# A change to a kernel

A Trainium2 kernel in raw Bass. Each change is traced through the code before it is run; then its result is given, and at the end why.

## The inputs

From the reference program:

~~~python
D_MODEL = 2048
BATCH = 1
SEQ = 512
DEPTH = 1
DEC_BATCH = 8
DEC_SEQ = 8
PAST_LEN = 2048
PAGE_SIZE = 128
ATT_WIDTH = D_MODEL // 2
SSM_WIDTH = D_MODEL - ATT_WIDTH
HEAD_DIM = 128
N_ATT_HEADS = ATT_WIDTH // HEAD_DIM
SSM_GROUP = 16
N_SSM_GROUPS = SSM_WIDTH // SSM_GROUP
SSM_STATE = 64
D_FF = 4 * D_MODEL
Q_BLOCK = 128
ALPHA = (2 * DEPTH) ** 0.25
BETA = (8 * DEPTH) ** -0.25
LN_EPS = 1e-5
N_MOD = 6
IN_COLS = 3 * ATT_WIDTH + N_ATT_HEADS + SSM_WIDTH
SCALE = HEAD_DIM ** -0.5
FORGET_BIAS_LO = 2.0
FORGET_BIAS_HI = 10.0
kernel_name = "fox_s5_parallel_heads_deepnorm_adaln_step"
~~~

The reference program's inputs, by name, type and shape:

~~~text
x_prompt: float32 [1, 512, 2048]
x_sample: float32 [8, 8, 2048]
c_prompt: float32 [1, 2048]
c_sample: float32 [8, 2048]
cache_k: float32 [1, 160, 128, 8, 128]
cache_v: float32 [1, 160, 128, 8, 128]
cache_logf: float32 [1, 160, 128, 8]
state_ssm_re: float32 [1, 8, 64, 64]
state_ssm_im: float32 [1, 8, 64, 64]
page_table: int32 [8, 16]
w_ada: float32 [1, 2048, 12288]
b_ada: float32 [1, 12288]
w_in: float32 [1, 2048, 4104]
b_f: float32 [1, 8]
w_o: float32 [1, 2048, 2048]
a_re: float32 [1, 64, 64]
a_im: float32 [1, 64, 64]
log_dt: float32 [1, 64]
b_re: float32 [1, 64, 64, 16]
b_im: float32 [1, 64, 64, 16]
c_re: float32 [1, 64, 16, 64]
c_im: float32 [1, 64, 16, 64]
d_skip: float32 [1, 64, 16]
w_glu: float32 [1, 64, 16, 32]
b_glu: float32 [1, 64, 32]
ln1_g: float32 [1, 2048]
ln1_b: float32 [1, 2048]
w_up: float32 [1, 2048, 8192]
w_down: float32 [1, 8192, 2048]
ln2_g: float32 [1, 2048]
ln2_b: float32 [1, 2048]
~~~

## The kernel

This version passes the check below. Parts that the changes do not touch are left out, as marked.

~~~python
import math
from contextlib import ExitStack
import concourse.bass as bass
from concourse import mybir
ALU = mybir.AluOpType
ACT = mybir.ActivationFunctionType
AX = mybir.AxisListType
F32 = mybir.dt.float32
F32R = mybir.dt.float32r
I32 = mybir.dt.int32
P = 128
D = 2048
KC = D // P
SEQ = 512
NB = 8
# ... lines 16 to 26 left out
GC = 16
NST = 64
T = 8
NCH = SEQ // T
NJ = NCH + NB
GP = G // 2
FF = 4 * D
NMOD = 6
# ... lines 35 to 47 left out
GK = 2
CW = 512
# ... lines 50 to 59 left out
        return (2 if (c % 2 == 0) == (c < 12) or c < 8 else 5) + t
    return t - 3
def program(nc, a, o):
    with ExitStack() as ctx:
        base = 16512
        end = 229368
        def at(name, shape, off, dt=F32):
            n = 4
            for s in shape[1:]:
                n *= s
            assert base + off + n <= end, (name, base + off + n, end)
            return nc.alloc_sbuf_tensor_at(name, shape, dt, offset=base + off)
        REUSED = {"page0": ("ada_full0", 176), "page1": ("ada_full1", 176), "page2": ("ada_full2", 176),
                  "page3": ("adb_full0", 864), "page4": ("c_raw", 256), "page5": ("c_in", 32),
                  "page6": ("bada_in", 16), "page7": ("adb_full1", 848), "page8": ("bf_in", 48),
                  "page9": ("U_in", 128), "page10": ("prm_in", 160), "page11": ("bt_in", 32),
                  "kt_a": ("ada_g", 24), "kt_v": ("ada_m", 24), "kturn_d": ("ada_t", 24),
                  "page_used": ("ada_used", 192), "s_cp": ("p_exp", 32), "s_mx": ("p_mx", 32),
                  "s_done": ("p_s", 32), "n_acc": ("p_acc", 8), "n_ev": ("p_n", 32), "mx": ("lf_w", 1),
                  "d_const": ("hsel", 1), "totl": ("lf_e", 1), "offs": ("f_acc", 1), "D": ("lg", 1),
                  "D_out": ("v_out", 64), "exp": ("p_T", 32), "pt_t": ("p_t", 32), "pt_ev": ("kout", 8),
                  "o_n": ("kturn", 8), "o_T": ("tokT", 3), "o_ev": ("lfT", 1), "z2": ("lfo", 1),
                  "mix_hi": ("X_re", 16), "mix_lo": ("X_im", 16), "mix_lo_v": ("silu", 1), "x1": ("X_t", 16), "r_hi": ("X_T", 16),
                  "r_lo": ("s_acc", 16), "r_sq": ("S_ev", 16), "y_row": ("y_acc", 16), "y_out": ("gelu", 16),
                  "y_acc2": ("glu", 16), "qz0": ("gain", 1), "qz": ("powers", 1), "draw0": ("bb", 1),
# ... lines 85 to 91 stand in the diff
            return REUSED[name][1] if name in REUSED else 0
        def S(name):
            if name in REUSED:
                name = REUSED[name][0]
            if name not in sems:
                sems[name] = ctx.enter_context(nc.semaphore(name))
            return sems[name]
        pos = [0]
        def const(name, shape, dt=F32):
            n = 4
            for s in shape[1:]:
                n *= s
            t = at(name, shape, pos[0], dt)
            pos[0] += -(-n // 32) * 32
            return t
        W0 = 20224
        ident = const("ident", [P, P])
        diag = const("diag", [P, P])
        scT = const("scT", [P, KC, 32])
        later = const("later", [P, P])
        modT = const("modT", [P, NMOD * KC, 1 + NB])
        badaT = const("badaT", [P, NMOD * KC])
        ones = const("ones", [1, P])
        stats = const("stats", [P, 4, 6])
        FIN0 = pos[0]
# ... lines 117 to 128 left out
        assert pos[0] <= W0, pos[0]
        SL = GK * CW * 4
        raw = [at(f"raw{i}", [P, GK, CW], W0 + i * SL) for i in range(NR)]
        whi = [at(f"whi{i}", [P, GK, CW], W0 + (NR + i) * SL, F32R) for i in range(NW)]
        wlo = [at(f"wlo{i}", [P, GK, CW], W0 + (NR + NW + i) * SL, F32R) for i in range(NW)]
        adr = [at(f"adr{i}", [P, GK, CW], W0 + (NR + 2 * NW + i) * SL) for i in range(3)]
# ... lines 135 to 139 left out
        ps = [ctx.enter_context(nc.psum_tensor(f"ps{i}", [P, 512], F32)) for i in range(8)]
# ... lines 141 to 174 left out
        NGC = KC // GK
# ... lines 176 to 204 left out
        def pe_chunk(e, c, g0, gl0, kinds, nk, hi, lo, sm, free, after=None, need=None, close=True, end=None,
                     tiles=range(TILES), where=bank):
            for gi in range(nk // GK if end is None else end):
                e.wait_ge(S("w_lo"), g0 + gi + 1)
                hw, lw = whi[(gl0 + gi) % NW], wlo[(gl0 + gi) % NW]
                for k2 in range(GK):
                    k = gi * GK + k2
                    for t in tiles:
# ... lines 213 to 218 left out
                        if t < NT and kinds == "w":
                            n = slice(t * P, t * P + P)
                            nc.tensor.matmul(acc[:, :], hw[:, k2, n], hi[:, k, :], start=st, stop=False)
                            nc.tensor.matmul(acc[:, :], hw[:, k2, n], lo[:, k, :], start=False, stop=False)
                            mm = nc.tensor.matmul(acc[:, :], lw[:, k2, n], hi[:, k, :], start=False, stop=en)
                        elif t < NT:
                            n = slice(t * P, t * P + P)
                            nc.tensor.matmul(acc[:, :], hi[:, k, n], hw[:, k2, :], start=st, stop=False)
                            nc.tensor.matmul(acc[:, :], lo[:, k, n], hw[:, k2, :], start=False, stop=False)
                            mm = nc.tensor.matmul(acc[:, :], hi[:, k, n], lw[:, k2, :], start=False, stop=en)
                        else:
                            nc.tensor.matmul(acc[:, :], sm[:, k, :], hw[:, k2, :], start=st, stop=False)
                            mm = nc.tensor.matmul(acc[:, :], sm[:, k, :], lw[:, k2, :], start=False, stop=en)
                        if t == tiles[-1] and k2 == GK - 1:
# ... lines 233 to 237 left out
        def norm_dve(e, own, name, src, t, wait, rnd=0, dst=None, st=None):
# ... lines 239 to 297 left out
        def modulate(e, own, j):
            if j == 0:
                e.wait_ge(S("a_val"), NGR - 2)
            for k in range(4 * j, 4 * j + 4):
                nc.vector.tensor_scalar(xv[:, k, :], xv[:, k, :], modT[:, KC + k, 0:1], modT[:, k, 0:1], ALU.mult,
# ... lines 303 to 308 left out
            sc = modT[:, KC + 4 * j:KC + 4 * j + 4, 1:1 + NB].unsqueeze(3).to_broadcast(shape)
            sh = modT[:, ks, 1:1 + NB].unsqueeze(3).to_broadcast(shape)
# ... lines 311 to 330 left out
        def turn_rows(e, own, name, shift):
            for i, (t, q) in enumerate(GROUPS):
# ... lines 333 to 339 left out
                sc = modT[:, (shift + 1) * KC + 8 * q:(shift + 1) * KC + 8 * q + 8, 1:1 + NB]
                sh = modT[:, shift * KC + 8 * q:shift * KC + 8 * q + 8, 1:1 + NB]
# ... lines 342 to 345 left out
        def turn_cols(e, name, i, shift):
# ... lines 347 to 350 left out
            for b in range(4):
                k = 4 * q + b
                ins = nc.scalar.activation(
                    val2[i % 2][:, b * P:b * P + P], ps[turn_bank(i)][:, b * P:b * P + P], ACT.Identity,
                    scale=modT[:, (shift + 1) * KC + k, 0:1], bias=modT[:, shift * KC + k, 0:1])
# ... lines 356 to 372 left out
        ADA = NMOD * D // CW
        ADA1 = 2 * D // CW
        GATES = [2, 5]
        ADA_FULL = [f"ada_full{i}" for i in range(3)] + [f"adb_full{i}" for i in range(3)]
        ADB0 = [16 * len(range(3 + i, ADA1 * KC // GK, 6)) for i in range(3)]
        ORD = list(range(12)) + list(range(20, 24)) + list(range(12, 20))
        NGP = 48
        def ada_src(n, q):
            return wada[q * GK * P:(q + 1) * GK * P, n * CW:n * CW + CW].rearrange("(k p) n -> p k n", p=P)
        ADA2 = ADA1 + NGP // 4
        def gate_index(p):
            m = ORD[p]
            return 4 * GATES.index(m // 4) + m % 4 if m // 4 in GATES else None
        def ada_events(x):
            n, ph = ADA1 + x // 4, x % 4
            if ADA1 < n <= ADA2 and ph == 2:
                return "turn", n - 1
            if ADA1 < n <= ADA2 and ph == 3 and gate_index(n - 1) is not None:
                return "gate", n - 1
            return None
        def ada_ready(e):
            e.wait_ge(S("ada_g"), ADA2)
            e.wait_ge(S("ada_m"), ADA2)
# ... lines 396 to 398 left out
        def gate_dma(e, ev):
# ... lines 400 to 403 left out
            q = ORD[m] % 4
# ... lines 405 to 411 left out
        def ada_evac(e, own, ev):
            kind, m = ev
            i = gate_index(m)
            if kind == "turn":
                e.wait_ge(S("ada_t"), m + 1)
                x = 4 * ORD[m]
                m4 = modT[:, x:x + 4, :]
                own(nc.vector.tensor_reduce(
                    m4, ps[7][:, :].rearrange("p (b j i) -> p b i j", b=4, j=4)[:, :, 0:9, :], AX.X, ALU.add))
                nc.vector.tensor_tensor(m4, m4, badaT[:, x:x + 4].unsqueeze(2).to_broadcast([P, 4, 9]),
                                        ALU.add).then_inc(S("ada_m"), 1)
# ... lines 423 to 427 left out
        def ada_event_pe(e, ev):
            kind, m = ev
            i = gate_index(m)
            if kind == "turn":
                e.wait_ge(S("ada_g"), m + 1)
                e.wait_ge(S("ada_m"), m)
                done = sum(1 for k in range(ADA1, m) if gate_index(k) is not None)
# ... lines 435 to 440 left out
            e.wait_ge(S("ada_m"), m + 1)
            for b in range(4):
                mm = nc.tensor.transpose(ps[7][0:1 + NB, b * P:b * P + P], modT[:, 4 * ORD[m] + b, :], ident[:, :])
            mm.then_inc(S("gate_acc"), 1)
        def ada_slot(e, x):
            n, ph = ADA1 + x // 4, x % 4
            if ph == 0 and ADA1 + 2 <= n < ADA2:
                e.wait_ge(S("ada_g"), n - 1)
            if x == 4:
                e.wait_ge(S("lg"), 1)
            for q in (2 * ph, 2 * ph + 1) if x < NGP else ():
                g = (n - ADA1) * NGC + q
                e.wait_ge(S(f"adb_full{g % 3}"), ADB0[g % 3] + 16 * (g // 3) + 16)
                for k2 in range(GK):
                    k = q * GK + k2
                    j = k % 4
                    mm = nc.tensor.matmul(ps[5 + n % 2][32 * j:32 * j + 32, :], scT[:, k, :], adr[g % 3][:, k2, :],
                                          start=k < 4, stop=k >= KC - 4)
                mm.then_inc(S("ada_used"), 1)
# ... lines 460 to 474 left out
        NGT = len(PJ) * NGC
# ... lines 476 to 511 left out
        def p_pool(e):
# ... lines 513 to 536 left out
            for t in range(NT):
                e.wait_ge(S("kout"), 2 * t + 2)
                e.dma_start(o["k_prompt"][0, 0, t * P:t * P + P].rearrange("s h d -> s (h d)"),
                            kout[t][:, :]).then_inc(S(f"k_out{t % 2}"), 16)
# ... lines 541 to 557 left out
            e.wait_ge(S("cc"), 2)
            for i in range(2):
                done = ("Y_re", "Y_im")[i]
                for k in range(2):
# ... lines 562 to 565 left out
                    cr, ci = (cc[:, x, gs, :].unsqueeze(2).to_broadcast(sh) for x in (0, 1))
# ... lines 567 to 571 left out
        def p_pe(e):
# ... lines 573 to 627 left out
            def values(h):
# ... lines 629 to 631 left out
                else:
                    e.wait_ge(S("cc"), h + 1)
# ... lines 634 to 693 left out
        def p_act(e):
# ... lines 695 to 708 left out
            def shares(h):
                for i in range(NT):
# ... lines 711 to 713 left out
                    nc.scalar.activation(w, w, ACT.Identity, scale=prc[:, n:n + 1]).then_inc(S("p_n"), 1)
# ... lines 715 to 723 left out
            for h in range(H):
# ... lines 725 to 732 left out
                if h == 0:
                    for i in range(2):
# ... lines 735 to 737 left out
                        nc.scalar.activation(cc[:, i], cT, ACT.Copy, scale=(1.0, -1.0)[i]).then_inc(S("cc"), 1)
                if h == H - 1:
                    e.wait_ge(S("powers"), 1)
                    nc.scalar.activation(ps[3][:, :], PR[:, :, :, :].rearrange("p i g t -> p (i g t)"), ACT.Copy).then_inc(
                        S("prp"), 1)
# ... lines 743 to 768 left out
        Hst = at("Hst", [P, NCH + 1, 2, GP], R0 + 16384)
        bb = at("bb", [P, 2, GP, GC], W0 + 111104)
        bt = at("bt", [P, 2, GP, GC], W0 + 40960)
        cc = at("cc", [P, 2, GP, GC], W0 + 115200)
        Mb = [at(f"Mb{i}", [P, 8, P], R0 + 33280 + 4096 * i) for i in range(3)]
        P9 = at("P9", [P, T + 1, 2, GP], R0 + 49664)
        PR = at("PR", [P, 2, GP, T], R0 + 56064)
        hs = at("hs", [P, 2, NB, GP], R0 + 47616)
        prm = at("prm", [P, 16, GP], R0 + 51968)
        rt = at("rt", [P, 2, 2, GP], R0 + 54016)
        prmr = at("prmr", [GP, 2, P], R0 + 54528)
        h0 = at("h0", [P, 2, NB, GP], R0 + 45568)
        bgi = at("bgi", [8, 2, 8, GC], R0 + 58112)
        bgT = at("bgT", [P, 2, 8], R0 + 59392)
        d32 = at("d32", [32, GP], R0 + 59776)
        d32i = at("d32i", [GP, 32], R0 + 59904)
        ldi = at("ldi", [1, G], R0 + 60032)
        eye16 = at("eye16", [32, GC], R0 + 60288)
        dT = at("dT", [32, GC], R0 + 60352)
        L16 = at("L16", [P, 2, GP], R0 + 60416)
        h0r = at("h0r", [P, 2, 2, P], R0 + 16384)
        hout = at("hout", [P, 2, 3, P], W0 + 118784)
        zr = at("zr", [P, 8, T, NJ], R0 + 16384)
        XP = 4
        GLN = T * NJ // 2
# ... lines 794 to 803 stand in the diff
        K_PART = {1: ADA2 + 1, 5: ADA2 + 2}
# ... lines 805 to 823 stand in the diff
            e.wait_ge(S("ada_g"), p + 1)
            e.wait_ge(S("ada_m"), p)
# ... lines 826 to 832 stand in the diff
            e.wait_ge(S("ada_used"), NGC * (p + 1))
            nc.scalar.activation(gparw[p % 2][:, :], ps[4 + p % 2][:, :], ACT.Copy).then_inc(S("ada_g"), 1)
        def adw_mod(e, p):
# ... lines 836 to 842 stand in the diff
            e.wait_ge(S("p_o"), H)
            e.wait_ge(S("tok_ev"), 2)
            e.wait_ge(S("k_out0"), 32)
            e.wait_ge(S("k_out1"), 32)
            e.wait_ge(S("lf_out"), 32)
            e.wait_ge(S("usb_out"), 128)
            e.wait_ge(S("ust_out"), 128)
            e.wait_ge(S("v_out"), 64)
        def s_sp(e):
            p_done(e)
            for g in range(GW, GW + 3):
                adw_load(e, g)
            for i, n in enumerate(["state_ssm_re", "state_ssm_im"]):
                for k in range(2):
                    e.dma_start(h0r[:, i, k, :], a[n][0, 4 * k:4 * k + 4].rearrange(
                        "b (gp r) n -> (b gp) (r n)", r=2)).then_inc(S("prm_in"), 16)
            for g in range(GW + 3, GW + 8):
                adw_load(e, g)
# ... lines 861 to 873 stand in the diff
                    e.dma_start(zs_d[256 * q:256 * q + 256].rearrange("(g e) t j -> t e g j", e=GC)[t],
                                Z[t * GC:t * GC + GC, 16 * q:16 * q + 16, :]).then_inc(S("z_out"), 16)
            def z_load(q):
                e.wait_ge(S("z_out"), 128 * q + 128)
                e.wait_ge(S("y_acc"), 4 * q + 4)
                e.dma_start(zg[:, 2 * q:2 * q + 2, :], zs_d[256 * q:256 * q + 256].rearrange(
                    "(k f) t j -> f k (t j)", f=P)).then_inc(S("zg_in"), 16)
            for b in range(8):
                if b >= 3:
                    e.wait_ge(S("y_acc"), 2 * (b - 2))
                if b == 6:
                    z_load(0)
                for s in range(T):
                    w = (T - 1 - s) * GC
                    e.dma_start(Mb[b % 3][s * GC:s * GC + GC, :, :],
                                kpad_d[8 * b:8 * b + 8, :, w:w + P].rearrange("g c w -> c g w")).then_inc(
                        S(f"M_in{b % 3}"), 16)
                if b == 2:
                    e.wait_ge(S("wbd0"), 1)
                    for r in range(8):
                        for i in range(2):
                            e.dma_start(wbd[r * GC:r * GC + GC, :, i, r * GC:r * GC + GC],
                                        a["w_glu"][0][:, :, i * GC:(i + 1) * GC].rearrange(
                                            "(k r) c e -> r c k e", r=8)[r]).then_inc(S("wbd"), 16)
                if b == 4:
# ... lines 899 to 920 left out
        def s_pe(e):
# ... lines 922 to 947 left out
            for b in range(NX):
                if b + 1 < NX:
                    turn(b + 1)
                inputs(b)
                if b >= 2:
                    adw_pe(e, GW + b - 2)
                if b in X_TURN:
                    adw_turn(e, X_TURN[b])
            e.wait_ge(S("prm_in"), 160)
            for i in range(2):
                for k in range(2):
                    mm = nc.tensor.transpose(ps[2][:, (2 * i + k) * P:(2 * i + k + 1) * P], h0r[:, i, k, :], ident[:, :])
            mm.then_inc(S("prm_T"), 1)
            e.wait_ge(S("Kbd"), 1)
            e.wait_ge(S("s_prm"), 1)
            e.wait_ge(S("Y_re"), 2)
            e.wait_ge(S("Y_im"), 2)
            for b in range(8):
                if b >= 2:
                    e.wait_ge(S("K_ev"), b - 1)
                for q in range(4):
                    gp = 4 * b + q
                    acc = ps[6 + b % 2]
                    nc.tensor.matmul(acc[0:32, q * P:q * P + P], Kbd[:, 0, gp, :], Y[0][:, gp, 0:T, :], start=True,
                                     stop=False)
                    nc.tensor.matmul(acc[0:32, q * P:q * P + GC], dd[:, gp, :], eye16[:, :], start=False, stop=False,
                                     skip_group_check=True)
# ... lines 975 to 989 stand in the diff
                    for k in range(2):
                        nc.tensor.transpose(ps[0][:, (2 * i + k) * P:(2 * i + k + 1) * P],
                                            hs[:, i, 4 * k:4 * k + 4, :].rearrange("p b g -> p (b g)"), ident[:, :])
                    mm = nc.tensor.transpose(ps[1][0:GP, i * P:i * P + P], Hst[:, NCH, i, :], ident[:, :])
                mm.then_inc(S("h_T"), 1)
            e.wait_ge(S("Hd"), 2)
            e.wait_ge(S("S_ev"), NX)
            def outputs(b):
                e.wait_ge(S(f"M_in{b % 3}"), 128 * (b // 3) + 128)
                if b >= 2:
                    e.wait_ge(S("gelu"), 2 * b - 2)
                for q in range(4):
                    gp = 4 * b + q
                    acc = [ps[2 + 2 * (b % 2) + r][:, q * NJ:q * NJ + NJ] for r in range(2)]
                    for r in range(2):
                        nc.tensor.matmul(acc[r], Mb[b % 3][:, 2 * q + r, :], U[:, 2 * gp + r, :], start=True,
                                         stop=False)
                    for i in range(2):
                        for r in range(2):
                            rp = slice(r * 64, r * 64 + 64)
                            mm = nc.tensor.matmul(acc[r], Y[i][rp, gp, 1:T + 1, :], Hd[rp, i, gp, :], start=False,
                                                  stop=i == 1)
                            if q == 3 and i == 1:
                                mm.then_inc(S("y_acc"), 1)
# ... lines 1014 to 1019 stand in the diff
                    k, half = n // 2, n % 2
                    if n >= 2:
                        e.wait_ge(S("glu"), n - 1)
                    for i in range(2):
                        mm = nc.tensor.matmul(ps[6 * (n % 2) + i][:, 0:GLN], wbd[:, k, i, :],
                                              zg[:, k, half * GLN:half * GLN + GLN], start=True, stop=True)
                    mm.then_inc(S("glu_acc"), 1)
            for b in range(8):
# ... lines 1028 to 1033 stand in the diff
                    nc.tensor.matmul(ps[1][:, 0:H], later[:, :], totl[:, :], start=True, stop=True).then_inc(
                        S("offs"), 1)
                if b % 2 == 1 and b >= 3:
                    gates(b // 2 - 1)
            gates(3)
        def s_pool(e):
            own = owns["pool"]
            p_done(e)
            e.dma_start(pageid[:, :], a["page_table"].rearrange("b (k o) -> (b k) o", o=1)).then_inc(S("pageid"), 16)
            e.dma_start(pages[:, :], a["page_table"].rearrange("(o b) k -> o (b k)", o=1)).then_inc(S("pages_in"), 16)
            nc.gpsimd.memset(zt[:, :, :], 0.0).then_inc(S("zt"), 1)
            nc.gpsimd.memset(Kbd[:, :, :, :], 0.0).then_inc(S("Kbd0"), 1)
            e.wait_ge(S("K_acc"), 8)
            e.wait_ge(S("s_acc"), NX)
            nc.gpsimd.memset(wbd[:, :, :, :], 0.0).then_inc(S("wbd0"), 1)
            e.wait_ge(S("pageid"), 16)
# ... lines 1050 to 1055 stand in the diff
            e.wait_ge(S("D_out"), B("D_out") + 16)
            e.wait_ge(S("y_acc"), 16)
            bias(e, 0)
        def x_part(e, own, b):
            gs = slice(2 * b, 2 * b + 2)
            sh = [P, 2, T, GC]
            side = b < XP
            tab = ps[3][:, :].rearrange("p (i g t) -> p i g t", i=2, g=GP) if side else PR
            pr, pi = (tab[:, k, gs, :].unsqueeze(3).to_broadcast(sh) for k in (0, 1))
            mid = [ps[2][:, i * 256:i * 256 + 256].rearrange("p (q t c) -> p q t c", q=2, t=T) if side else
                   (xtmp, xtmp2)[i][:, :, :, :] for i in (0, 1)]
            br, bi = (bb[:, k, gs, :].unsqueeze(2).to_broadcast(sh) for k in (0, 1))
            xr_, xi_ = (Xn[b % 2][:, i, :, :, :] for i in (0, 1))
            if b >= 2:
                e.wait_ge(S("X_t"), b - 1)
            if b:
                e.wait_ge(S("X_im"), b)
            nc.vector.tensor_tensor(xr_, pr, br, ALU.mult)
            nc.vector.tensor_tensor(mid[0], pi, bi, ALU.mult)
            nc.vector.tensor_tensor(xi_, pr, bi, ALU.mult)
            own(nc.vector.tensor_tensor(mid[1], pi, br, ALU.mult))
            nc.vector.tensor_tensor(xr_, xr_, mid[0], ALU.subtract).then_inc(S("X_re"), 1)
            nc.vector.tensor_tensor(xi_, xi_, mid[1], ALU.add).then_inc(S("X_im"), 1)
        def series(own, p, x, inv):
            own(nc.vector.tensor_scalar(p, x, 1.0 / inv[0], None, ALU.mult))
# ... lines 1081 to 1096 left out
        V = nc.vector
# ... lines 1098 to 1157 left out
        def s_dve(e):
            own = owns["dve"]
            V = nc.vector
            V.tensor_reduce(selj[:, :], ident[:, :].rearrange("p (j i) -> p i j", j=4), AX.X, ALU.add).then_inc(
                S("selj"), 1)
            e.wait_ge(S("bb"), 1)
            e.wait_ge(S("prp"), B("prp") + 1)
# ... lines 1165 to 1191 left out
            own(V.tensor_tensor(L16[:, 1], rt[:, 0, 1], rt[:, 1, 0], ALU.add))
            HC = NCH // 2
            ev, od = (Sj[:, 0:NCH].rearrange("p (a b) i g -> p a b i g", b=2)[:, :, b] for b in (0, 1))
            full = [P, HC, GP]
            f8r, f8i = (P9[:, T, i, :].unsqueeze(1).to_broadcast(full) for i in (0, 1))
            tmp = Hst[:, 33:33 + HC]
            for i in (0, 1):
                ins = V.tensor_tensor(tmp[:, :, i], ev[:, :, i], f8r, ALU.mult)
            own(ins)
            own(V.tensor_tensor(od, od, tmp, ALU.add))
            for i in (0, 1):
                ins = V.tensor_tensor(tmp[:, :, i], ev[:, :, 1 - i], f8i, ALU.mult)
            own(ins)
            V.tensor_tensor(od[:, :, 0], od[:, :, 0], tmp[:, :, 0], ALU.subtract)
            own(V.tensor_tensor(od[:, :, 1], od[:, :, 1], tmp[:, :, 1], ALU.add))
            l16r, l16i = (L16[:, i].unsqueeze(1).to_broadcast(sh) for i in (0, 1))
            for j in range(0, NCH, 2):
                V.tensor_tensor(rt[:, 0], Hst[:, j], l16r, ALU.mult)
                own(V.tensor_tensor(rt[:, 1], Hst[:, j], l16i, ALU.mult))
                own(V.tensor_tensor(rt[:, 0], rt[:, 0], Sj[:, j + 1], ALU.add))
                V.tensor_tensor(Hst[:, j + 2, 0], rt[:, 0, 0], rt[:, 1, 1], ALU.subtract)
                own(V.tensor_tensor(Hst[:, j + 2, 1], rt[:, 0, 1], rt[:, 1, 0], ALU.add))
            e.wait_ge(S("K_acc"), 8)
            e.wait_ge(S("k_out"), 32)
# ... lines 1216 to 1225 stand in the diff
            V.tensor_copy(Hd[:, 0, :, 0:NCH], Hst[:, 0:NCH, 0, :].rearrange("p j g -> p g j")).then_inc(S("Hd"), 1)
            l8r, l8i = (P9[:, T, i, :].unsqueeze(1).to_broadcast([P, NB, GP]) for i in (0, 1))
            for i in range(2):
                own(V.tensor_tensor(hs[:, i], h0[:, i], l8r, ALU.mult))
            own(V.tensor_tensor(hs[:, 0], hs[:, 0], Sj[:, NCH:NJ, 0, :], ALU.add))
            own(V.tensor_tensor(hs[:, 1], hs[:, 1], Sj[:, NCH:NJ, 1, :], ALU.add))
            hw = prm[:, 0:8, :]
            own(V.tensor_tensor(hw, h0[:, 1], l8i, ALU.mult))
            own(V.tensor_tensor(hs[:, 0], hs[:, 0], hw, ALU.subtract))
            own(V.tensor_tensor(hw, h0[:, 0], l8i, ALU.mult))
            V.tensor_tensor(hs[:, 1], hs[:, 1], hw, ALU.add).then_inc(S("hs"), 1)
            e.wait_ge(S("h_T"), 1)
            e.wait_ge(S("X_im"), NX)
            V.tensor_copy(hout[:, :, 0:2, :], ps[0][:, :].rearrange("p (i k n) -> p i k n", i=2, k=2)).then_inc(
                S("h_out"), 1)
            V.tensor_copy(hout[0:GP, :, 2, :], ps[1][0:GP, 0:2 * P].rearrange("p (i n) -> p i n", i=2)).then_inc(
                S("h_out"), 2)
            e.wait_ge(S("lf_in"), 16)
            e.wait_ge(S("one"), 1)
            for h in range(H):
                own(V.tensor_tensor_scan(pre[:, h, :], one[:, :], lfr[:, :, h], 0.0, ALU.mult, ALU.add))
            V.tensor_copy(totl[:, :], pre[:, :, PAGE - 1]).then_inc(S("totl"), 1)
            e.wait_ge(S("offs"), B("offs") + 1)
            own(V.tensor_copy(offs[:, :], ps[1][:, 0:H]))
# ... lines 1250 to 1259 left out
        def s_act(e):
# ... lines 1261 to 1263 left out
                    e.wait_ge(S("Y_re"), 2)
                    e.wait_ge(S("Y_im"), 2)
                e.wait_ge(S("s_acc"), b + 1)
                nc.scalar.activation(Sj[:, :, :, 2 * b:2 * b + 2].rearrange("p j i q -> p q i j"),
                                     ps[b % 2][:, 0:4 * NJ].rearrange("p (q i j) -> p q i j", q=2, i=2),
                                     ACT.Copy).then_inc(S("S_ev"), 1)
            for b in range(NX):
                e.wait_ge(S("X_t"), b + 1)
                if b >= 2:
                    e.wait_ge(S("s_acc"), b - 1)
                nc.scalar.activation(XT[b % 2][:, :, :], ps[6 + b % 2][:, :].rearrange("p (q n) -> p q n", q=4),
                                     ACT.Copy).then_inc(S("X_T"), 1)
                if b:
                    state_inputs(b - 1)
                if b in X_PART:
                    adw_part(e, X_PART[b])
                if b in X_MOD:
                    adw_mod(e, X_MOD[b])
            state_inputs(NX - 1)
            for b in range(8):
                e.wait_ge(S("K_acc"), b + 1)
                nc.scalar.activation(Kst[:, 4 * b:4 * b + 4, :], ps[6 + b % 2][0:32, :].rearrange(
                    "p (q w) -> p q w", q=4), ACT.Copy).then_inc(S("K_ev"), 1)
                if b in K_PART:
                    adw_part(e, K_PART[b])
# ... lines 1289 to 1302 stand in the diff
                for n in range(4 * q, 4 * q + 4):
                    k, half = n // 2, n % 2
                    z = zr[:, k, :, :].rearrange("p t j -> p (t j)")[:, half * GLN:half * GLN + GLN]
                    e.wait_ge(S("glu_acc"), n + 1)
                    nc.scalar.activation(z, ps[6 * (n % 2) + 1][:, 0:GLN], ACT.Sigmoid,
                                         bias=bgT[:, 1, k:k + 1]).then_inc(S("sig"), 1)
            for b in range(16):
                e.wait_ge(S("y_acc"), b + 1)
# ... lines 1311 to 1316 stand in the diff
        NPOOL = a["cache_k"].shape[1]
        RING = 12
        KTB = [0, 1, 5, 6]
        PTB = [7, 5]
        KG = PAST // 512
        NG = NB * KG
        d_d = scratch("d_d", (NB * PAGES, H, PAGE))
        pg = [at(f"pg{i}", [P, AW], W0 + 4096 * i) for i in range(RING)]
        KT = [at(f"KT{i}", [P, H, 512], W0 + 49152 + 16384 * i) for i in range(2)]
        lfr = at("lfr", [P, PAGE, H], R0 + 65536)
        pre = at("pre", [P, H, PAGE], W0 + 75776)
        one = at("one", [P, PAGE], W0 + 79872)
        totl = at("totl", [P, H], W0 + 80384)
        offs = at("offs", [P, H], W0 + 80416)
        sc = [at(f"sc{i}", [P, PAST + NQ], W0 + 81920 + 8224 * i) for i in range(2)]
        qz = at("qz", [P, H, NB, 2 * NQ], W0 + 98368)
        DZ = W0 + 114816
        PT = [at(f"PT{i}", [P, 4, 2 * NQ], DZ + 256 * i) for i in range(4)]
        sel = at("sel", [40, P], DZ + 1024, F32R)
        outO = at("outO", [P, 2, P], DZ + 2048)
        cm8 = at("cm8", [P, NQ], DZ + 3072)
        mxs = at("mxs", [P, KG + 1], DZ + 3104)
        nmx = at("nmx", [P, 2], DZ + 3168)
        lsum = at("lsum", [P, 2], DZ + 3200)
# ... lines 1341 to 1616 left out
        assert pos[0] + 4096 <= W0
# ... lines 1618 to 1626 left out
        assert pos[0] + 4096 <= W0
# ... lines 1628 to 1639 left out
        feps = at("feps", [P, 1], FIN0 + 160)
        fw = [at(f"fw{i}", [P, GK, CW], X0 + 53248 + 4096 * i, F32R) for i in range(5)]
        rw = [at(f"rw{i}", [P, GK, CW], R0 + 40960 + 4096 * i, F32R) for i in range(2)]
        rawl = [at(f"rawl{i}", [P, GK, CW], W0 + i * SL, F32R) for i in range(NR)]
# ... lines 1644 to 1688 left out
        def weight_src(kind, q, x):
            rows = slice(q * GK * P, (q + 1) * GK * P)
# ... lines 1691 to 1695 left out
            return a["w_down"][0][f * CW + q * GK * P:f * CW + (q + 1) * GK * P, n * CW:n * CW + CW]
# ... lines 1697 to 1710 left out
        def stream(e, split, chunks, evac, after=None):
# ... lines 1712 to 1824 left out
        def f_act(e):
# ... lines 1826 to 1842 left out
            def xn_act(t):
                r = tile_rows(t)
                e.wait_ge(S("a_nb"), t + 1)
                nc.scalar.activation(xn2[0:r, :], yt[0:r, t, :], ACT.Identity, scale=soft[0:r, 6:7],
# ... lines 1847 to 1922 left out
            def deviation(i):
                r = tile_rows(FT[i])
                e.wait_ge(S("fin_m"), B("fin_m") + i + 1)
                if i == 0:
                    e.wait_ge(S("feps"), B("feps") + 1)
# ... lines 1928 to 1930 left out
                nc.scalar.activation(fstd[0:r, i % 2:i % 2 + 1], fsq[0:r, i % 2:i % 2 + 1], ACT.Sqrt, scale=1.0 / D,
                                     bias=feps[0:r, :]).then_inc(S("fin_std"), 1)
            for i, t in enumerate(FT):
# ... lines 1934 to 1942 left out
                for n in range(4):
# ... lines 1944 to 1946 left out
                    nc.scalar.activation(junk[0:r, :], yt[0:r, t, n * CW:n * CW + CW], ACT.Identity, scale=-1.0 / D,
                                         accum_out=fsum[0:r, i % 2, n:n + 1]).then_inc(S("fin_s"), 1)
            deviation(TILES - 1)
        def f_pe(e):
# ... lines 1951 to 1977 left out
            for t in TB:
                acc = ps[bank_b(t, c)]
                for gi in range(ng - NW, ng):
# ... lines 1981 to 1983 left out
                    for k2 in range(GK):
                        k = gi * GK + k2
                        if t < NT:
                            r = slice(t * P, t * P + P)
                            nc.tensor.matmul(acc[:, :], xhi[:, k, r], hw[:, k2, :], start=False, stop=False)
                            nc.tensor.matmul(acc[:, :], xlo[:, k, r], hw[:, k2, :], start=False, stop=False)
                            mm = nc.tensor.matmul(acc[:, :], xhi[:, k, r], lw[:, k2, :], start=False,
                                                  stop=k == KC - 1)
                        else:
                            nc.tensor.matmul(acc[:, :], xsm[:, k, :], hw[:, k2, :], start=False, stop=False)
                            mm = nc.tensor.matmul(acc[:, :], xsm[:, k, :], lw[:, k2, :], start=False,
# ... lines 1995 to 2036 left out
            for i, t in enumerate(FT):
                for n in range(4):
# ... lines 2039 to 2041 left out
                    for k in range(4):
                        x = 2 * n + k // GK
                        if i == 0 and k % GK == 0:
                            e.wait_ge(S("w_lo"), FG + FS.index(x) + 1)
                        hw, lw = FHI[x][:, k % GK, :], FLO[x][:, k % GK, :]
# ... lines 2047 to 2056 left out
        def f_dve(e):
# ... lines 2058 to 2230 left out
            V.memset(feps[:, :], EPS).then_inc(S("feps"), 1)
# ... lines 2232 to 2263 left out
            def centre(i):
# ... lines 2265 to 2273 left out
                V.scalar_tensor_tensor(znorm[i % 2][0:r, :], yt[0:r, t, :], fmean[0:r, i % 2:i % 2 + 1],
                                       grow2[0:r, :], ALU.add, ALU.mult).then_inc(S("fin_z"), 1)
            def finish(i):
# ... lines 2277 to 2279 left out
                e.wait_ge(S("fin_z"), B("fin_z") + i + 1)
# ... lines 2281 to 2297 left out
        def _(e):
# ... lines 2299 to 2302 left out
            for n in range(ADA1):
                for q in range(NGC):
                    g = n * NGC + q
                    if g >= 6:
                        e.wait_ge(S("ada_used"), g - 5)
                    e.dma_start((raw + adr)[g % 6][:, :, :],
                                wada[q * GK * P:(q + 1) * GK * P, n * CW:n * CW + CW].rearrange(
                                    "(k p) n -> p k n", p=P)).then_inc(S(ADA_FULL[g % 6]), 16)
            def load_p(g):
                col, q = PJ[g // NGC][1], g % NGC
                load_w(e, g, g, win[q * GK * P:(q + 1) * GK * P, col:col + CW], g < NR)
            for g in range(3):
                e.wait_ge(S("ada_used"), ADA1 * NGC - 3 + g)
                load_p(g)
            e.wait_ge(S("ada_used"), ADA1 * NGC)
            for x in range(len(PJ) * NGC):
                for g in (2 * x, 2 * x + 1) if x < NGP else ():
                    if g >= 3:
                        e.wait_ge(S("ada_used"), ADA1 * NGC + g - 2)
                    n, q = ORD[ADA1 + g // NGC], g % NGC
                    e.dma_start(adr[g % 3][:, :, :], ada_src(n, q)).then_inc(S(f"adb_full{g % 3}"), 16)
                if x + 3 < len(PJ) * NGC:
# ... lines 2325 to 2332 left out
        def _(e):
# ... lines 2334 to 2361 left out
            own(nc.gpsimd.memset(scT[:, :, :], 0.0))
# ... lines 2363 to 2370 left out
            nc.gpsimd.tensor_tensor(wfl[:, :, 0:H], wfr[:, :, :], wfh[:, :, 0:H].bitcast(F32),
                                    ALU.subtract).then_inc(S("wf"), 1)
# ... lines 2373 to 2418 left out
        def _(e):
# ... lines 2420 to 2423 left out
            for n in range(ADA1):
                e.wait_ge(S("ada_used"), NGC * (n + 1))
                if n >= 2:
                    e.wait_ge(S("ada_t"), n - 1)
                nc.scalar.activation(gpart[n % 2][:, :], ps[n % 2][:, :], ACT.Copy).then_inc(S("ada_g"), 1)
# ... lines 2429 to 2443 left out
            NGT = len(PJ) * NGC
            e.wait_ge(S("fcum"), 1)
            for g in range(NGT + LAG):
                if 6 <= g < NGP + 6 and (g - 6) % 4 == 0:
                    n = ADA1 + (g - 6) // 4
                    e.wait_ge(S("ada_used"), NGC * (n + 1))
                    nc.scalar.activation(gpart[n % 2][:, :], ps[5 + n % 2][:, :], ACT.Copy).then_inc(S("ada_g"), 1)
                if g >= NGC + LAG - 1 and (g - LAG + 1) % NGC == 0:
                    c = (g - LAG + 1) // NGC - 1
                    kind, _, half = PJ[c]
                    e.wait_ge(S("w_used"), NGC * (c + 1))
# ... lines 2455 to 2468 left out
        def _(e):
# ... lines 2470 to 2476 left out
            e.wait_ge(S("scT"), 1)
            def ada_turn(n):
                e.wait_ge(S("ada_g"), n + 1)
                if n >= 2:
                    e.wait_ge(S("ada_m"), n - 1)
# ... lines 2482 to 2485 left out
            for n in range(ADA1):
                if n >= 2:
                    e.wait_ge(S("ada_g"), n - 1)
                for q in range(NGC):
                    g = n * NGC + q
                    e.wait_ge(S(ADA_FULL[g % 6]), 16 * (g // 6) + 16)
                    for k2 in range(GK):
                        k = q * GK + k2
                        j = k % 4
                        mm = nc.tensor.matmul(ps[n % 2][32 * j:32 * j + 32, :], scT[:, k, :], (raw + adr)[g % 6][:, k2, :],
                                              start=k < 4, stop=k >= KC - 4)
                    mm.then_inc(S("ada_used"), 1)
# ... lines 2498 to 2501 left out
            ada_turn(ADA1 - 1)
            e.wait_ge(S("wf"), 1)
# ... lines 2504 to 2514 left out
            for c, (kind, _, _) in enumerate(PJ):
# ... lines 2516 to 2518 left out
                pe_chunk(e, c, c * NGC, c * NGC, "x" if kind == "v" else "w", KC, xhi, xlo, xsm, free,
# ... lines 2520 to 2525 left out
        def _(e):
# ... lines 2527 to 2532 left out
            nc.vector.tensor_copy(scT[:, :, 0:9], ps[6][:, 0:KC * 16].rearrange("p (k i) -> p k i", k=KC)[:, :, 0:9]
                                  ).then_inc(S("scT"), 1)
            e.wait_ge(S("scT"), 1)
# ... lines 2536 to 2540 left out
            for n in range(ADA1):
                e.wait_ge(S("ada_t"), n + 1)
                m4 = modT[:, 4 * n:4 * n + 4, :]
                own(nc.vector.tensor_reduce(
                    m4, ps[2 + n % 2][:, :].rearrange("p (b j i) -> p b i j", b=4, j=4)[:, :, 0:9, :], AX.X, ALU.add))
                nc.vector.tensor_tensor(m4, m4, badaT[:, 4 * n:4 * n + 4].unsqueeze(2).to_broadcast([P, 4, 9]),
                                        ALU.add).then_inc(S("ada_m"), 1)
                if 2 <= n + 1 < TILES:
                    first_norm(n + 1)
                if n >= 4:
                    e.wait_ge(S("ada_m"), n + 1)
# ... lines 2552 to 2571 left out
            NGT = len(PJ) * NGC
            for g in range(NGT + LAG):
                if g >= 3 and ada_events(g - 3):
                    ada_evac(e, own, ada_events(g - 3))
                if g >= NGC + LAG - 1 and (g - LAG + 1) % NGC == 0:
                    c = (g - LAG + 1) // NGC - 1
# ... lines 2578 to 2602 left out
    arrays, ins, outs = {}, {}, {}
# ... lines 2604 to 2606 left out
        ins[name] = nc.dram_tensor(f"in_{name}", x.shape, mybir.dt.from_np(x.dtype), kind="ExternalInput").ap()
# ... lines 2608 to 2612 left out
~~~

## The check

Each version is built for the chip and then run in the instruction-level simulator with its race detector on. The run must end, and the outputs must be finite and agree with the reference within bounds. A version can fail by a data race, a semaphore race, a deadlock, NaN or inf, wrong values, a read of memory that it has not written, or a refusal by the build. The simulator fills memory that was never written with NaN and refuses most reads of bytes that still belong to an earlier tile.

## Change 1, to the kernel above

~~~diff
--- before.py
+++ after.py
@@ -85,7 +85,7 @@
                   "raw_full3": ("k_out", 32), "raw_full4": ("zg_in", 64), "raw_full5": ("adb_full2", 832),
                   "p_sum": ("scT", 1), "selj": ("lf_l", 1), "x1_in": ("wf_in", 16), "g2_in": ("gb_in", 48), "fin_q": ("sig", 16),
                   "fin_std": ("s_prm", 1), "fin_m": ("K_ev", 8), "fin_s": ("K_acc", 8), "fin_y": ("m_val", 20),
-                  "fin_z": ("h_T", 1), "feps": ("wf", 1), "prp": ("cc", 2), "hst": ("cc", 3)}
+                  "fin_z": ("h_T", 1), "feps": ("wf", 1), "prp": ("cc", 2), "hst": ("cc", 4), "scan_end": ("cc", 3)}
         sems = {}
         owns = {}
         def B(name):
@@ -794,10 +794,14 @@
         adw = [at(f"adw{i}", [P, GK, CW], R0 + 33280 + 4096 * i) for i in range(3)]
         gparw = [at(f"gparw{i}", [P, CW], pos[0] + 2048 * i) for i in range(2)]
         assert pos[0] + 4096 <= W0
+        adx = [at(f"adx{i}", [P, GK, CW], W0 + 73728 + 4096 * i) for i in range(4)]
         selj = at("selj", [P, 32], FIN0)
         GW = 2 * NGP
         GK0 = GW + NX - 2
-        GR = GK0 + 16
+        GR = GK0 + 14
+        assert GR + 4 == NGC * (ADA - ADA1)
+        def adw_buf(g):
+            return adw[g % 3] if g < GR else adx[g - GR]
         X_PART = {10: ADA2}
         X_TURN = {12: ADA2}
         X_MOD = {13: ADA2}
@@ -805,19 +809,20 @@
         K_TURN = {3: ADA2 + 1, 7: ADA2 + 2}
         K_MOD = {4: ADA2 + 1}
         def adw_load(e, g):
-            if g >= GW + 3:
+            if GW + 3 <= g < GR:
                 e.wait_ge(S("ada_used"), ADA1 * NGC + g - 2)
-            e.dma_start(adw[g % 3][:, :, :], ada_src(ORD[ADA1 + g // NGC], g % NGC)).then_inc(
+            e.dma_start(adw_buf(g)[:, :, :], ada_src(ORD[ADA1 + g // NGC], g % NGC)).then_inc(
                 S(f"adb_full{g % 3}"), 16)
         def adw_pe(e, g):
             p, q = ADA1 + g // NGC, g % NGC
             if q == 0 and p >= ADA2 + 2:
                 e.wait_ge(S("ada_g"), p - 1)
-            e.wait_ge(S(f"adb_full{g % 3}"), ADB0[g % 3] + 16 * (g // 3) + 16)
+            if g < GR:
+                e.wait_ge(S(f"adb_full{g % 3}"), ADB0[g % 3] + 16 * (g // 3) + 16)
             for k2 in range(GK):
                 k = q * GK + k2
                 j = k % 4
-                mm = nc.tensor.matmul(ps[4 + p % 2][32 * j:32 * j + 32, :], scT[:, k, :], adw[g % 3][:, k2, :],
+                mm = nc.tensor.matmul(ps[4 + p % 2][32 * j:32 * j + 32, :], scT[:, k, :], adw_buf(g)[:, k2, :],
                                       start=k < 4, stop=k >= KC - 4)
             mm.then_inc(S("ada_used"), 1)
         def adw_turn(e, p):
@@ -826,7 +831,7 @@
             if p == ADA2:
                 e.wait_ge(S("selj"), B("selj") + 1)
             for b in range(4):
-                mm = nc.tensor.matmul(ps[3][:, 16 * b:16 * b + 9], gparw[p % 2][:, b * P:b * P + P], selj[:, 0:9],
+                mm = nc.tensor.matmul(ps[3 if p < ADA - 1 else 7][:, 16 * b:16 * b + 9], gparw[p % 2][:, b * P:b * P + P], selj[:, 0:9],
                                       start=True, stop=True)
             mm.then_inc(S("ada_t"), 1)
         def adw_part(e, p):
@@ -836,7 +841,7 @@
             e.wait_ge(S("ada_t"), p + 1)
             for b in range(4):
                 x = 4 * ORD[p] + b
-                ins = nc.scalar.activation(modT[:, x, :], ps[3][:, 16 * b:16 * b + 9], ACT.Identity,
+                ins = nc.scalar.activation(modT[:, x, :], ps[3 if p < ADA - 1 else 7][:, 16 * b:16 * b + 9], ACT.Identity,
                                            bias=badaT[:, x:x + 1])
             ins.then_inc(S("ada_m"), 1)
         def p_done(e):
@@ -861,13 +866,16 @@
             e.wait_ge(S("zt"), 1)
             e.dma_start(kpad_d.rearrange("g c w -> (g c) w").rearrange("(p x) w -> p x w", p=P)[:, :, 0:112],
                         zt[:, :, :]).then_inc(S("k_out"), 16)
-            for g in range(GW + 8, NGC * (ADA - ADA1)):
+            for g in range(GW + 8, GR):
                 adw_load(e, g)
+            e.wait_ge(S("k_out"), 16)
             e.wait_ge(S("K_ev"), 8)
             e.dma_start(kpad_d.rearrange("(gp r) c w -> (r c) gp w", r=2)[:, :, 112:240], Kst[:, :, :]).then_inc(
                 S("k_out"), 16)
+            e.wait_ge(S("ada_used"), NGC * ADA - 4)
+            for g in range(GR, GR + 4):
+                adw_load(e, g)
             e.wait_ge(S("k_out"), 32)
-            e.wait_ge(S("ada_used"), NGC * ADA)
             def z_store(q):
                 e.wait_ge(S("gelu"), 4 * q + 4)
                 for t in range(T):
@@ -975,15 +983,18 @@
                     mm = nc.tensor.matmul(acc[0:32, q * P:q * P + P], Kbd[:, 1, gp, :], Y[1][:, gp, 0:T, :],
                                           start=False, stop=True)
                 mm.then_inc(S("K_acc"), 1)
-                adw_pe(e, GK0 + 2 * b)
-                adw_pe(e, GK0 + 2 * b + 1)
+                if b < 7:
+                    adw_pe(e, GK0 + 2 * b)
+                    adw_pe(e, GK0 + 2 * b + 1)
                 if b in K_TURN:
                     adw_turn(e, K_TURN[b])
-            for g in range(GR, NGC * (ADA - ADA1)):
+            for g in range(GR + 1, GR + 4):
+                e.wait_ge(S(f"adb_full{g % 3}"), ADB0[g % 3] + 16 * (g // 3) + 16)
+            e.wait_ge(S("scan_end"), B("scan_end") + 1)
+            for g in range(GR, GR + 4):
                 adw_pe(e, g)
-            adw_turn(e, ADA - 1)
-            e.wait_ge(S("ada_g"), ADA)
-            e.wait_ge(S("ada_m"), ADA)
+            e.wait_ge(S("ada_g"), ADA - 1)
+            e.wait_ge(S("ada_m"), ADA - 1)
             def states():
                 e.wait_ge(S("hs"), 1)
                 for i in range(2):
@@ -1014,6 +1025,7 @@
             def gates(q):
                 e.wait_ge(S("zg_in"), 16 * q + 16)
                 if q == 0:
+                    e.wait_ge(S("ada_m"), ADA)
                     e.wait_ge(S("wbd"), 256)
                     e.wait_ge(S("D"), B("D") + 1)
                 for n in range(4 * q, 4 * q + 4):
@@ -1028,6 +1040,7 @@
                 outputs(b)
                 if b == 0:
                     states()
+                    adw_turn(e, ADA - 1)
                 if b == 1:
                     e.wait_ge(S("totl"), B("totl") + 1)
                     e.wait_ge(S("h_out"), 3)
@@ -1050,6 +1063,7 @@
             e.indirect_dma_start(lfr[:, :, :].rearrange("p s h -> p (s h)"), None,
                                  a["cache_logf"][0].rearrange("n s h -> n (s h)"),
                                  bass.IndirectOffsetOnAxis(ap=pageid[:, 0:1], axis=0)).then_inc(S("lf_in"), 16)
+            e.wait_ge(S("ada_used"), NGC * ADA)
             nc.gpsimd.memset(one[:, :], 1.0).then_inc(S("one"), 1)
             e.wait_ge(S("D"), B("D") + 1)
             e.dma_start(d_d[:, :, :], pre[:, :, :]).then_inc(S("D_out"), 16)
@@ -1216,10 +1230,10 @@
             e.wait_ge(S("s_acc"), NX)
             V.tensor_copy(Hd[:, :, :, NCH:NJ], h0[:, :, :, :].rearrange("p i b g -> p i g b"))
             he, ho = (Hst[:, 0:NCH].rearrange("p (a b) i g -> p a b i g", b=2)[:, :, b] for b in (0, 1))
-            for i in (0, 1):
-                V.tensor_tensor(ho[:, :, i], he[:, :, i], f8r, ALU.mult)
-                ins = V.tensor_tensor(od[:, :, i], he[:, :, 1 - i], f8i, ALU.mult)
-            own(ins)
+            V.tensor_tensor(ho[:, :, 0], he[:, :, 0], f8r, ALU.mult)
+            V.tensor_tensor(od[:, :, 0], he[:, :, 1], f8i, ALU.mult)
+            V.tensor_tensor(ho[:, :, 1], he[:, :, 1], f8r, ALU.mult).then_inc(S("scan_end"), 1)
+            own(V.tensor_tensor(od[:, :, 1], he[:, :, 0], f8i, ALU.mult))
             own(V.tensor_tensor(ho, ho, ev, ALU.add))
             V.tensor_tensor(ho[:, :, 1], ho[:, :, 1], od[:, :, 1], ALU.add).then_inc(S("hst"), 1)
             own(V.tensor_tensor(ho[:, :, 0], ho[:, :, 0], od[:, :, 0], ALU.subtract))
@@ -1289,14 +1303,13 @@
                 if b in K_MOD:
                     adw_mod(e, K_MOD[b])
             adw_mod(e, ADA - 2)
-            adw_part(e, ADA - 1)
-            adw_mod(e, ADA - 1)
             e.wait_ge(S("hst"), B("hst") + 1)
             e.wait_ge(S("K_acc"), 8)
             e.wait_ge(S("k_out"), 32)
             e.wait_ge(S("s_acc"), NX)
             nc.scalar.activation(Hd[:, 1, :, 0:NCH], Hst[:, 0:NCH, 1, :].rearrange("p j g -> p g j"),
                                  ACT.Copy).then_inc(S("Hd"), 1)
+            adw_part(e, ADA - 1)
             def sigmoids(q):
                 if q == 0:
                     e.wait_ge(S("h_out"), 3)
@@ -1311,6 +1324,8 @@
                 zv = Z[:, 8 * (b // 2):8 * (b // 2) + 8, :].rearrange("p (q r) j -> p q r j", r=2)[:, :, b % 2, :]
                 nc.scalar.activation(zv, ps[2 + b % 4][:, 0:4 * NJ].rearrange(
                     "p (g j) -> p g j", g=4), ACT.Gelu_apprx_tanh).then_inc(S("gelu"), 1)
+                if b == 1:
+                    adw_mod(e, ADA - 1)
                 if b % 4 == 3 and b >= 7:
                     sigmoids(b // 4 - 1)
             sigmoids(3)
~~~

### Trace

1. The diff in order.
 - REUSED: `hst` base on `cc` goes 3 to 4; `scan_end` enters at 3.
 - `adx`, four 4096-byte buffers at W0+73728 to W0+90112; `GR` becomes `GK0 + 14`; `adw_buf` selects.
 - `adw_load` and `adw_pe`: loads and reads of g >= GR use `adx` and skip the per-group waits.
 - `adw_turn`, `adw_part`/`adw_mod` area: p = ADA-1 uses ps[7] instead of ps[3].
 - `s_sp`: last four loads move after the Kst store; waits on `k_out` 16 and `ada_used` NGC*ADA-4 are new; the wait for NGC*ADA goes.
 - `s_pe`: last K trip has no `adw_pe`; three `adb_full` waits, one `scan_end` wait, four groups; the last turn goes after `states()`; `gates(0)` waits `ada_m`.
 - `s_pool`: `one` waits `ada_used`.
 - `s_dve`: four products written out without the loop, `scan_end` signalled.
 - `s_act`: last part follows the Hd copy; last mod follows gelu 1.

2. Counts. NGC = 16/2 = 8, ADA = 24, ADA1 = 8, ADA2 = 20, GW = 96. GP = 32 at two per `x_part` gives NX = 16. GK0 = 110, GR = 124, and GR + 4 = 128 = 8*16, so the assert holds. K trips b = 0..6 run g = 110..123; the tail runs 124..127. Every g is run once, and `ada_used` ends at 64+128 = 192, which matches the `page_used` base.

3. `cc` values. `p_act` raises it to 2, `prp` to 3, `scan_end` to 4, `hst` to 5. The DVE waits `prp` (3) before any scan work, so `scan_end` cannot be counted before `prp`. The `hst` instruction follows the `scan_end` one in the DVE's strict FIFO with an `own` wait between them. PE waits 4, ACT waits 5. Each value has one meaning.

4. Can the shared `adb_full` semaphores be met early? 124 and 127 use `adb_full1`, 125 uses `adb_full2`, 126 uses `adb_full0`. The tail waits for 125, 126 and 127. For 127 the value is 160+16*42+16 = 848, the total of all loads on that semaphore, so both 124 and 127 have landed in full. The Trainium skill's DMA page warns that two DMAs sharing a semaphore can satisfy a partial wait with mixed increments; here no wait uses the intermediate 832 of 124. For 125 the value is 160+656+16 = 832 and for 126 it is 176+672+16 = 864, the listed totals.

5. `adw` and Mb. Mb occupies R0+33280 on, the same bytes as `adw`. The former guard was `ada_used` 192. Now 188 means g = 123 is finished, which is the last reader of `adw`; 124..127 read `adx`. SP waits 188 before loads and Mb. The weaker wait suffices.

6. `adx` against later tenants. `adx0`/`adx1` cover `pre` (75776 to 79872), `one` (79872 to 80384), `totl` and `offs`; `adx2`/`adx3` cover most of `sc0`. Does `one` race? Pool now waits `ada_used` 192 before its memset. `pre` is written by the DVE after `e.wait_ge(S("one"), 1)`, so after the same point. `totl` and `offs` follow. `sc` belongs to the attention phase, after later PE work; its first writer is among omitted lines.

7. `adx` against earlier tenants. SP has waited `zt` (k_out 16), K_ev 8 (so K_acc 8, so Kbd and the K products are read), and 188. Could Kst, 32*128*4 = 16384 bytes, lie there with its store still in flight, as `k_out` 32 is waited only after the loads? Its address is omitted. The pre-change Pool memset of `one` waited K_acc 8 but not the Kst store, so Kst cannot span 79872 in a passing kernel; that excludes an exact match with `adx`. A partial overlap in `adx2`/`adx3`, or U, Y or Hd there, cannot be settled from the printed lines. The existing `k_out` 32 waits before Hd writes suggest, without proving it, that Kst shares with Hd.

8. PE accumulation. p = 23 accumulates in ps[5]: g = 120, 121 at b = 5, 122, 123 at b = 6, then the tail. No other printed user of ps[5] falls between; K uses ps[6] and ps[7]. `start=k < 4` is set only in g = 120 and 121. g = 120 waits `ada_g` 22, given by part 21 at K_PART[1], which needs 176 = 64+112; g = 111 is done at b = 0. Part 22 needs 184, so g = 119 at b = 4, before its place at b = 5.

9. Banks in the output phase. `outputs(0)` writes ps[2], ps[3]: mod 22 read ps[3], and PE waits `ada_m` 23. `outputs(1)` writes ps[4], ps[5]: part 22 is covered by `ada_g` 23; part 23 reads ps[5], and `adw_turn(23)`, ahead of `outputs(1)`, waits `ada_g` 24. The turn writes ps[7], last read by ACT's K_ev 8. PE has passed `Hd` 2 and `ada_g` 24, both after K_ev 8 on ACT's FIFO. `gates(0)` writes ps[6], ps[7] at n = 1, and the new `ada_m` 24 wait covers mod 23's read. `states()` uses ps[0], ps[1]. No conflict is left.

10. Is there a cycle? SP: 188 needs PE g = 123, which needs K_ev, `ada_g` 22 and earlier loads. PE tail: needs SP's loads and `scan_end`. DVE before `scan_end`: K_acc 8 (PE done), `k_out` 32 (SP issues the store before the 188 wait), s_acc. ACT: K loop, mod 22 (turn 22 at PE b = 7), `hst`, Hd, part 23 (192, from the tail). PE: `Hd`, `outputs(0)`, `hs`, turn 23. ACT: gelu 0 and 1 need only y_acc 2 from `outputs(0)`, then mod 23 needs turn 23, which precedes `outputs(1)`. Pool: 192 comes before any PE wait on `totl`. No cycle appears.

11. DVE products. `ho0 = he0*f8r`, `od0 = he1*f8i`, `ho1 = he1*f8r`, `od1 = he0*f8i`: the four old values. he and ho are disjoint slots, so order is free. `own` still sits on the last product; the next add reads ho and `ev`, with earlier products complete in FIFO.

12. gparw and modT. Part 23 writes gparw[1], last read by turn 21, which PE finished before the tail's `ada_used`. mod 23 writes modT 76..79 (ORD[23] = 19); `gates(0)` waits for it, long before the later phases that would use it. selj at FIN0 is now read a little later; no printed writer hits it in between.

13. Weighing. The reduced waits are each matched by a line. The riskiest new access is the load into `adx` and its later reuse by `one`/`pre`; the 192 wait on Pool closes the latter, and `k_out` 16, K_ev 8 and 188 guard the former, with addresses of earlier tenants unseen. The forecast is that the version passes, with a race in `adx`'s earlier bytes as the remaining risk.

Verdict before the run: it passes the check (chance of passing: 75 in 100).

### Result

The version passed the check. It also gave the right result on a Trainium2 chip.

## Why change 1 passed

A near version failed with a data race:

~~~text
RaceCondition: Single-core race (core 0)
WRITE(adx1_179) without proper synchronization with prior op WRITE(one_199) which is Pool instruction #105, but this WRITE is only synchronized with Pool instructions through #102. The current op is SDMA packets on HWDGE queue of SP (qSPDynamicHW) engines 0,1,2,3,4,5,6,7,8,9,10,11,12,13,14,15 (#308 on engine 0).
Prior Instruction I-5741 :  PL Memset out=[dt.float32@one_199_set:[[128, 128], [1, 128]]] mode=Const constant=1065353216  update:S[one]++1
[cut]
~~~

From that version to this one:

~~~diff
--- before.py
+++ after.py
@@ -1064,4 +1064,5 @@
                                  a["cache_logf"][0].rearrange("n s h -> n (s h)"),
                                  bass.IndirectOffsetOnAxis(ap=pageid[:, 0:1], axis=0)).then_inc(S("lf_in"), 16)
+            e.wait_ge(S("ada_used"), NGC * ADA)
             nc.gpsimd.memset(one[:, :], 1.0).then_inc(S("one"), 1)
             e.wait_ge(S("D"), B("D") + 1)
~~~

The four last weight loads now land in `adx`, and these bytes already have later tenants. `adx1` spans W0+77824 to W0+81920; `one` sits at W0+79872 to W0+80384, inside it, and the top of `pre` lies there too. Pool fills `one` early: its earlier waits cover `K_acc`, `s_acc` and `pageid`, none of which follows the SP loads.

The line that holds it is `e.wait_ge(S("ada_used"), NGC * ADA)` before the memset. It needs 24*8 = 192, reached only when PE has finished g = 127. PE reads group 127 only after `adb_full2` reaches 832, `adb_full0` 864 and `adb_full1` 848, so every `adx` load has landed and every read is done. DVE writes `pre` after `e.wait_ge(S("one"), 1)`, so the same line orders `pre`, then `totl` and `offs`.

The near version differs by that line alone. Its message names the pair: `WRITE(adx1_179)` from SP's DMA against `WRITE(one_199)`, Pool's memset I-5741, the DMA ordered only after Pool instructions through #102. The rule, a DMA's write to bytes that another engine has written needs proper synchronization with that write, comes from the message; the overlap comes from the code's offsets. The near version on a chip: not run.

The trace in hindsight. The forecast was right. Step 6 decided it: it placed `one` inside the `adx` range, asked whether it races, and closed that with the wait for 192 that the near version lacks. The recounts agree: 188 for g = 123, 832, 864 and 848 for the tail semaphores, `cc` values 4 and 5.

Step 7 left open a partial overlap with Kst, U, Y or Hd, whose addresses are left out; the clean run settles it for the simulator. Step 6 left the first writer of `sc` to omitted lines, settled the same way. Steps 9 and 10, which found no bank conflict and no cycle, are borne out by the pass.

To carry over. When loads are moved into a buffer laid over a later tenant's bytes, add up both address ranges, then check that the tenant's first write, on whichever engine makes it, waits for the last read of the loaded data.
